# A change to a kernel

A Trainium2 kernel in raw Bass for eight cores. Each change is traced through the code before it is run; then its result is given, and at the end why.

## The inputs

From the reference program:

~~~python
D_MODEL = 1024
BATCH = 4
SEQ = 4096
DEPTH = 1
MEM_LEN = 256
HEAD_DIM = 64
N_ATTN_HEADS = 8
ATTN_WIDTH = N_ATTN_HEADS * HEAD_DIM
CONV_WIDTH = D_MODEL - ATTN_WIDTH
MIX_WIDTH = ATTN_WIDTH + CONV_WIDTH
IN_PROJ_COLS = 3 * ATTN_WIDTH + 3 * CONV_WIDTH
DILATED_PATTERNS = ((128, 1), (512, 4), (2048, 16))
SEQ_PAD_MULT = max(w for w, _ in DILATED_PATTERNS)
N_BUCKETS = 32
BUCKET_MAX_EXACT = N_BUCKETS // 2
BUCKET_MAX_DISTANCE = 2048
SHORT_CONV_K = 3
FFN_CONV_K = 3
D_FF = 2816
N_MEM_HEADS = 4
MEM_HEAD_DIM = D_MODEL // N_MEM_HEADS
EPS = 1e-6
def setup_inputs(seed: int = 0) -> dict:
    key = jax.random.key(seed)
    ks = iter(jax.random.split(key, 32))
    f32 = jnp.float32
    L = DEPTH
    def dense(shape, fan_in):
        return jax.random.normal(next(ks), shape, f32) * fan_in ** -0.5
    def gain(shape):
        return 1.0 + 0.02 * jax.random.normal(next(ks), shape, f32)
    return {
        "x": jax.random.normal(next(ks), (BATCH, SEQ, D_MODEL), f32),
        "mem": jax.random.normal(next(ks), (BATCH, MEM_LEN, D_MODEL), f32),
        "rel_bias": 0.2 * jax.random.normal(next(ks), (N_ATTN_HEADS, N_BUCKETS), f32),
        "g_mix": gain((L, D_MODEL)),
        "w_in": dense((L, D_MODEL, IN_PROJ_COLS), D_MODEL),
        "w_short_conv": dense((L, SHORT_CONV_K, CONV_WIDTH), SHORT_CONV_K),
        "g_attn_out": gain((L, ATTN_WIDTH)),
        "g_conv_out": gain((L, CONV_WIDTH)),
        "w_out": dense((L, MIX_WIDTH, D_MODEL), MIX_WIDTH),
        "g_xattn": gain((L, D_MODEL)),
        "g_mem": gain((L, D_MODEL)),
        "w_xq": dense((L, D_MODEL, D_MODEL), D_MODEL),
        "w_xk": dense((L, D_MODEL, D_MODEL), D_MODEL),
        "w_xv": dense((L, D_MODEL, D_MODEL), D_MODEL),
        "w_xo": dense((L, D_MODEL, D_MODEL), D_MODEL),
        "g_ffn": gain((L, D_MODEL)),
        "w_up": dense((L, D_MODEL, 2 * D_FF), D_MODEL),
        "w_ffn_conv": dense((L, FFN_CONV_K, 2 * D_FF), FFN_CONV_K),
        "b_ffn_conv": 0.02 * jax.random.normal(next(ks), (L, 2 * D_FF), f32),
        "w_down": dense((L, D_FF, D_MODEL), D_FF),
        "g_final": gain((D_MODEL,)),
    }
~~~

## The kernel

This version passes the check below. Parts that the changes do not touch are left out, as marked.

~~~python
import math
from contextlib import ExitStack
import numpy as np
import concourse.bass as bass
import concourse.mybir as mybir
from concourse.bass_utils import run_bass_kernel_spmd
F32, BF16 = mybir.dt.float32, mybir.dt.bfloat16
AF = mybir.ActivationFunctionType
ALU = mybir.AluOpType
P = 128
E0, NE = 2046, 2050
EB = [(0, 412), (412, 410), (822, 410), (1232, 410), (1642, 408)]
NEB, EBW = 5, 412
CTX = [(0, 256), (256, 384), (640, 384), (1024, 384), (1408, 384), (1792, 256)]
OWN = [(2036, 396), (2432, 384), (2816, 384), (3200, 384), (3584, 256), (3840, 256)]
MAXN = 396
NVST = 8
FBW, NFB = 410, 5
NPAIR, NSLOT = 22, 3
DOWN_ORDER = (3, 4, 5, 6, 7, 0, 1, 2)
EPS = 1e-6
NV = 240
C_GMIX, C_GX, C_GMEM, C_GFFN, C_GFIN, C_GATT, C_GCONV, C_WSC, C_WFC, C_BFC, C_FLAG, C_EPS, C_TINY = \
    0, 8, 16, 24, 32, 40, 44, 48, 60, 192, 236, 237, 238
SB0 = 16512
def cols(start, step, count):
    return slice(start, start + step * (count - 1) + 1, step)
class Eng:
    def __init__(self, e):
        self.e = e
        self.past = {}
    def wait_ge(self, sem, v):
        if v > self.past.get(sem.name, 0):
            self.e.wait_ge(sem, v)
            self.past[sem.name] = v
def build_program():
    nc = bass.Bass("TRN2", target_bir_lowering=False)
    def din(name, shape):
        return nc.dram_tensor(name, shape, F32, kind="ExternalInput").ap()
# ... lines 40 to 44 left out
    def din_w(name, shape):
        return din(name, shape).rearrange("(kc p) n -> p kc n", p=128)
# ... lines 47 to 54 left out
    yT = nc.dram_tensor("yT", [1024, 2048], F32, kind="ExternalOutput").ap().rearrange("(c p) t -> p c t", p=128)
    vscr = nc.dram_tensor("vscr", [4096, 512], BF16, kind="Internal").ap()
    stack = ExitStack()
    def sem(name):
        return stack.enter_context(nc.semaphore(name))
    def sb(name, off, ncols, dt=F32):
        return nc.alloc_sbuf_tensor_at(name, [128, ncols], dt, offset=SB0 + off).ap()
    def v3(ap, a):
        return ap.rearrange("p (a b) -> p a b", a=a)
    vecs = sb("vecs", 0, NV)
    ones = sb("ones", 960, 128, BF16)
    kT3 = v3(sb("kT", 1216, 4 * 4096, BF16), 4)
    convT3 = v3(sb("convT", 33984, 4 * NE, BF16), 4)
    qT_all = sb("qT", 50400, 4 * NE, BF16)
    qT = [qT_all[:, NE * (3 - hp):NE * (4 - hp)] for hp in range(4)]
    V1 = v3(sb("V1", 66816, 18 * 512, BF16), 144)
    kmT3 = v3(sb("kmT", 204640, 8 * 256, BF16), 8)
    vmT3 = v3(sb("vmT", 208736, 8 * 256, BF16), 8)
    G_V, G_K, G_Q, G_B, G_C, G_X = 0, 1, 2, 3, 4, 5
    W_COL = {G_V: 2, G_K: 1, G_Q: 0, G_B: 3, G_C: 4, G_X: 5}
    w_in3 = [v3(sb(f"w_in{g}", 85504 + 8192 * g, 8 * 512, BF16), 8) for g in range(6)]
    xs = [sb(f"xs{i}", 134656 + 12672 * i, 8 * MAXN) for i in range(2)]
    hN = [sb(f"hN{i}", (160000, 167424)[i], 8 * MAXN, BF16) for i in range(2)]
    vst = [sb(f"vst{i}", off, 512, BF16) for i, off in enumerate((166336, 173760, 174784, 199296, 200320, 201344, 202368, 203392))]
    c_sb = sb("c_sb", 175808, MAXN)
    ub = v3(sb("ub", 177408, 4 * 400), 4)
    t1 = sb("t1", 183808, MAXN)
    rstd1 = sb("rstd1", 185408, MAXN)
    wm3 = [v3(sb(f"wm{i}", 187008 + 4096 * i, 8 * 256, BF16), 8) for i in range(2)]
    memn = sb("memn", 195200, 8 * 256, BF16)
    memn3 = v3(memn, 8)
    V4 = v3(sb("V4", 85504, 22 * 512, BF16), 176)
    V16 = v3(sb("V16", 134656, 32 * 512, BF16), 256)
    tab = sb("tab", 192288, 24 * 256, BF16)
    xtab = sb("xtab", 132928, 80, BF16)
    e_sb = [sb(f"e_sb{i}", 167680 + 2048 * i, 1024, BF16) for i in range(4)]
    acc3 = [v3(sb(f"acc{i}", (108288, 175872)[i], 2 * NE), 2) for i in range(2)]
    flags = sb("flags", 133120, 64, BF16)
    attnT3 = kT3[:, :, 0:NE]
    xall3 = v3(sb("xres", 50400, 8 * NE), 8)
    mix3 = (convT3, attnT3)
    w_out3 = v3(sb("w_out_sb", 116032, 8 * 1024, BF16), 8)
    sqo3 = [v3(sb(f"sqo{h}", (5344, 198880)[h], 4 * EBW, BF16), 4) for h in range(2)]
    rso = [[sb(f"rso{h}{i}", (13536, 21728)[h] + 1664 * i, EBW) for i in range(2)] for h in range(2)]
    lno = [sb(f"lno{h}", 29920 + 1664 * h, EBW) for h in range(2)]
    w_xqT3 = v3(sb("w_xqT_sb", 134656, 8 * 1024, BF16), 8)
    w_xo3 = v3(sb("w_xo_sb", 151040, 8 * 1024, BF16), 8)
    A3 = v3(sb("xA", 175872, 8 * 1024, BF16), 8)
# ... lines 103 to 122 left out
    def act_of(j, q):
        return actp[2 * j + q // 11][:, q % 11, :]
    psall = stack.enter_context(nc.psum_tensor("psall", [128, 4096], F32))
    def bank(i, n, c0=0):
        return psall[:, i * 512 + c0:i * 512 + c0 + n]
    def vcol(c):
        return vecs[:, c:c + 1]
    d_vecs, d_x = sem("d_vecs"), [sem(f"d_x{i}") for i in range(2)]
    d_win = [sem(f"d_win{g}") for g in range(6)]
    d_wm = [sem(f"d_wm{i}") for i in range(2)]
    d_v16, d_v4, d_tab, d_xtab = sem("d_v16"), sem("d_v4"), sem("d_tab"), sem("d_xtab")
# ... lines 134 to 146 left out
    s_c1, s_u1, s_k1, s_cv1, s_halo = sem("csb_act"), sem("u_dve"), sem("convtap_dve"), sem("conv_dve"), sem("halo_dve")
    s_T, s_vini = sem("T_act"), sem("vinit_dve")
    s_qk, s_e, s_p, s_av, s_acc = sem("qk_pe"), sem("exp_act"), sem("p_dve"), sem("av_pe"), sem("acc_dve")
    s_aln, s_ard = sem("denln_act"), sem("denrec_act")
    s_attn, s_attn3 = sem("attn_pool"), sem("attn_dve")
# ... lines 152 to 163 left out
    BL = [("c", i) + CTX[i] for i in range(len(CTX))] + [("o", i) + OWN[i] for i in range(len(OWN))]
    NB, NC = len(BL), len(CTX)
    NL = list(range(NC + 1)) + ["m"] + list(range(NC + 1, NB))
    norm_no = {k: a + 1 for a, k in enumerate(NL)}
    def xin(k):
        a = norm_no[k] - 1
        n = 256 if k == "m" else BL[k][3]
        return xs[a % 2][:, 0:8 * n], d_x[a % 2], 16 * (a // 2 + 1)
    def normed(k):
        return memn if k == "m" else hN[k % 2][:, 0:8 * BL[k][3]]
    def tiles_of(j):
        kind, i, t0, n = BL[j]
        first = t0 if kind == "c" else (2048 if i == 0 else t0)
        return list(range(first // 128, (t0 + n) // 128))
    def order_of(j):
        kind, i, t0, n = BL[j]
        vs = [("V", t_) for t_ in tiles_of(j)]
        ks = [("K", oc) for oc in range(4)]
        if kind == "c":
            return [("sq", j + 1)] + vs + [("st", j + 1), ("ln", j + 1), ("h", j + 1)] + ks
        qs = [("Q", oc) for oc in range(4)]
        gs = [(what, oc) for oc in range(4) for what in "BCX"]
        if i == 0:
            return ([("sq", "m")] + vs + [("st", "m"), ("ln", "m"), ("h", "m")] + ks + [("sq", j + 1)] + qs
                    + [("st", j + 1), ("ln", j + 1), ("h", j + 1)] + gs)
        if j == NB - 1:
            return vs + ks + qs + gs
        m = [("M", 2 * (i - 1) + k) for k in range(2)]
        return [("sq", j + 1)] + vs + [("st", j + 1), ("ln", j + 1)] + m[0:1] + ks + [("h", j + 1)] + qs + m[1:2] + gs
    orders = [order_of(j) for j in range(NB)]
    pg_no, bank_no, ev_no = {}, {("st", 0): 0}, {}
    n_bank, n_ev = 1, {"act": 0, "dve": 0}
    for j, order in enumerate(orders):
        for what, k in order:
            if what == "st":
                bank_no["st", k] = n_bank % 8
                n_bank += 1
            elif what in ("V", "K", "Q", "B", "C", "X", "M"):
                pg_no[j, what, k] = len(pg_no) + 1
                bank_no[j, what, k] = n_bank % 8
                n_bank += 1
                if what in ("V", "K", "Q", "M"):
                    on = "dve" if what == "K" and BL[j][0] == "c" else "act"
                    n_ev[on] += 1
                    ev_no[j, what, k] = (on, n_ev[on])
    own_no = {j: BL[j][1] for j in range(NB) if BL[j][0] == "o"}
    vt_list = [(j, t_) for j in range(NB) for t_ in tiles_of(j)]
    vt_no = {t_: k for k, (j, t_) in enumerate(vt_list)}
    N_PG, N_CV = len(pg_no), 4 * len(OWN)
    def v_dst(t_):
        if t_ >= 14:
            return V1[:, 8 * (t_ - 14):8 * (t_ - 14) + 8, :]
        return v3(vst[t_ % NVST], 8)
    def stores_of(i):
        return len(range(i, 14, NVST))
    def v_tile(d, r, m0):
        if d == 1:
            return V1, 8 * (m0 // 128 - 14), m0 >= 2048
        if d == 4:
            return V4, 8 * (r - 2 if m0 == 256 else 2 + 4 * ((m0 - 384) // 128) + r), m0 >= 512
        return V16, 8 * (16 * (m0 // 128) + r), m0 >= 128
    def unit(d, r, m0, col, n, q0, o0, ostep):
        return dict(d=d, r=r, m0=m0, col=col, n=n, q0=r + d * q0 - E0, o0=o0, ostep=ostep)
    batches = []
    for hp in range(4):
        n_grp = 0
        for c in range(4):
            m = 512 + 128 * c
            u = [[unit(4, r, m, 0, 128, m, r, 4), unit(4, r, m - 128, 128, 128, m, r, 4)] for r in range(4)]
            m = 2048 + 512 * c
            u += [[unit(1, 0, m + 128 * i, 0, 256, m + 128 * i, 128 * i, 1)] for i in range(3)]
            u.append([unit(1, 0, m + 384, 0, 128, m + 384, 384, 1), unit(1, 0, m - 128, 128, 128, m, 0, 1)])
            for k in range(4):
                batches.append(dict(hp=hp, kind="c", no=c, di=1 - k // 2, units=u[2 * k:2 * k + 2], first=k == 0, last=k == 3))
# ... lines 238 to 242 left out
        u = [unit(1, 0, 1920, 0, 2, 2046, 0, 1), unit(1, 0, 1792, 2, 2, 2046, 0, 1)]
        for k, r in enumerate((2, 3)):
            u += [unit(4, r, 384, 4 + k, 1, 511, k, 1), unit(4, r, 256, 6 + k, 1, 511, k, 1)]
        u += [unit(16, 14 + k, 0, 8 + k, 1, 127, k, 1) for k in range(2)]
        batches.append(dict(hp=hp, kind="x", no=0, di=0, units=[u], first=True, last=True))
    n_grp = 0
    for b_ in batches:
        b_["grp"] = n_grp
        n_grp += b_["last"]
    N_BT, N_GR = len(batches), n_grp
    hp_end = [max(i for i, b_ in enumerate(batches) if b_["hp"] == hp) + 1 for hp in range(4)]
    hp_grp = [batches[hp_end[hp] - 1]["grp"] + 1 for hp in range(4)]
    def by_token(acc, k):
        x = acc[:, :, 2:NE].rearrange("p a (r n) -> p a n r", r=4)[:, :, 128 * k:128 * k + 128, :]
        return x[:, 0, :, :], x[:, 1, :, :]
# ... lines 258 to 261 left out
    N_UP = len(up_items)
# ... lines 263 to 271 left out
    def place(key):
        bank_no[key] = len(placed) % 8
        placed.append(key)
    placed = []
    def place_o(j):
        if j + 1 < NEB:
            for half in range(2):
                place(("ost", j + 1, half))
        for oc in range(8):
            place(("op", j, oc))
    def place_fold(what):
        for k in range(16):
            place((what, k))
# ... lines 285 to 321 left out
    def ps(key, n, c0=0):
        return bank(bank_no[key], n, c0)
    block = stack.enter_context(nc.Block())
    @block.tensor
    def _(t):
        pe = Eng(t)
        free = {}
        def take(b):
            if b in free:
                pe.wait_ge(*free[b])
            return b
        def run(out, pairs):
            for i, (lhsT, rhs) in enumerate(pairs):
                m = t.matmul(out, lhsT=lhsT, rhs=rhs, start=i == 0, stop=i == len(pairs) - 1)
            return m
        def sums(b, sq3, nch, n, done):
            run(bank(take(b), n), [(ones, sq3[:, c, 0:n]) for c in range(nch)]).then_inc(done, 1)
        pe.wait_ge(s_ones, 1)
        def stat1(k):
            n = 256 if k == "m" else BL[k][3]
            pe.wait_ge(s_sq1, norm_no[k])
            b = bank_no["st", k]
            sums(b, v3(normed(k), 8), 8, n, s_st1)
            free[b] = (s_ln1, norm_no[k])
        def group(j, what, k):
# ... lines 347 to 349 left out
            if what == "V":
                pe.wait_ge(d_win[G_V], 16)
                c0 = 128 * k - t0
                pairs, w = [(h3[:, kc, c0:c0 + 128], w_in3[G_V][:, kc, :]) for kc in range(8)], 512
            elif what == "M":
# ... lines 355 to 358 left out
                run(bank(b, 256), [(w3[:, kc, 0:128], memn3[:, kc, :]) for kc in range(8)])
                run(bank(b, 256, 256), [(w3[:, kc, 128:256], memn3[:, kc, :]) for kc in range(8)]).then_inc(s_pg1, 1)
                free[b] = (s_ea1, ev_no[j, what, k][1])
                return
            else:
                g = {"K": G_K, "Q": G_Q, "B": G_B, "C": G_C, "X": G_X}[what]
                c0 = max(0, {"K": 2048 if kind == "o" else 0, "Q": E0}.get(what, 0) - t0)
                w = n - c0
                pe.wait_ge(d_win[g], 16)
                pairs = [(w_in3[g][:, kc, k * 128:(k + 1) * 128], h3[:, kc, c0:n]) for kc in range(8)]
            run(bank(b, w), pairs).then_inc(s_pg1, 1)
            if what in ("V", "K", "Q"):
                e, v_ = ev_no[j, what, k]
                free[b] = (s_ea1, v_) if e == "act" else (s_ed1, v_)
            else:
                m = own_no[j] * 4 + k + 1
                free[b] = {"B": (s_cv1, m), "C": (s_c1, m), "X": (s_u1, m)}[what]
        stat1(0)
        for j in range(NB):
            pe.wait_ge(s_h1, norm_no[j])
            pe.wait_ge(s_h1p, norm_no[j])
            for what, k in orders[j]:
                if what == "st":
                    stat1(k)
                elif what in ("V", "K", "Q", "B", "C", "X", "M"):
                    group(j, what, k)
        def queries(bt, u):
            q = qT[bt["hp"]]
            if bt["kind"] == "x":
                return q[:, u["q0"]:u["q0"] + u["n"]]
            q, s = v3(q[:, 2:NE], 4), u["q0"] - 2
            if u["d"] == 1:
                return q[:, :, s // 4:(s + u["n"]) // 4].rearrange("p r (t n) -> p t r n", n=32)
            if u["d"] == 4:
                return q[:, u["r"], s // 4:s // 4 + 128]
            return q[:, u["r"] % 4, cols(u["r"] // 4, 4, 128)]
        def qk(n):
            bt = batches[n]
            pe.wait_ge(s_ea1, n_ev["act"])
            pe.wait_ge(s_ed1, n_ev["dve"])
            for h in range(2):
                take(2 * (n % 2) + h)
            for ui, us in enumerate(bt["units"]):
                for u in us:
                    k0 = u["r"] + u["d"] * u["m0"]
                    for h in range(2):
                        rows = slice(64 * h, 64 * h + 64)
                        m = t.matmul(bank(2 * (n % 2) + h, u["n"], 256 * ui + u["col"]),
                                     lhsT=kT3[rows, bt["hp"], cols(k0, u["d"], 128)],
                                     rhs=queries(bt, u)[rows], start=True, stop=True)
            m.then_inc(s_qk, 1)
            for h in range(2):
                free[2 * (n % 2) + h] = (s_e, n + 1)
        def out_cols(bt, o, u):
            if bt["kind"] != "c":
                return o[:, u["o0"]:u["o0"] + u["n"]]
            if u["d"] == 4:
                return o[:, 128 * u["r"]:128 * u["r"] + 128]
            return v3(o, 4)[:, :, u["o0"] // 4:(u["o0"] + u["n"]) // 4].rearrange("p r (t n) -> p t r n", n=32)
        def av(n):
            bt = batches[n]
            b0 = 4 + 2 * (bt["grp"] % 2)
            if bt["first"]:
                take(b0)
                take(b0 + 1)
            pe.wait_ge(s_p, n + 1)
            pe.wait_ge(s_vini, 1)
            w = 10 if bt["kind"] == "x" else 512
            p_ = e_sb[n % 4]
            opened = not bt["first"]
            for ui, us in enumerate(bt["units"]):
                for k, u in enumerate(us):
                    V, row, own = v_tile(u["d"], u["r"], u["m0"])
                    if u["d"] == 4:
                        pe.wait_ge(d_v4, 16 * 6)
                    if u["d"] == 16:
                        pe.wait_ge(d_v16, 32)
                    end = bt["last"] and ui == len(bt["units"]) - 1 and k == len(us) - 1
                    c0 = 256 * ui + u["col"]
                    for b in range(2):
                        for h in range(2):
                            one = ones[:, 0:64] if own else flags
                            m = t.matmul(out_cols(bt, bank(b0 + b, 512)[64 * h:64 * h + 64, :], u),
                                         lhsT=one if b else V[:, row + 2 * bt["hp"] + h, :],
                                         rhs=p_[:, w * h + c0:w * h + c0 + u["n"]], start=not opened, stop=end)
                    opened = True
            m.then_inc(s_av, 1)
            if bt["last"]:
                for h in range(2):
                    free[b0 + h] = (s_acc, bt["grp"] + 1)
        qk(0)
        qk(1)
# ... lines 451 to 456 left out
        def ostat(j):
            for half in range(2):
                pe.wait_ge(s_osq, 2 * j + half + 1)
                b = bank_no["ost", j, half]
                sums(b, sqo3[half], 4, EB[j][1], s_ost)
                free[b] = (s_oln, 2 * j + half + 1)
        def oproj(j):
            e0, n = EB[j]
            if j + 1 < NEB:
                ostat(j + 1)
            pe.wait_ge(s_mx, 2 * j + 2)
            pe.wait_ge(d_wout, 16)
            for oc in range(8):
                b = take(bank_no["op", j, oc])
                run(bank(b, n), [(w_out3[:, kc, oc * 128:(oc + 1) * 128], mix3[1 - kc // 4][:, kc % 4, e0:e0 + n])
                                 for kc in range(8)]).then_inc(s_og, 1)
                free[b] = (s_oadd, 8 * j + oc + 1)
        def folded(b, m):
            free[b] = (s_fea, m // 2 + 1) if m % 2 == 0 else (s_fed, m // 2 + 1)
        def fold_A():
            pe.wait_ge(d_wxq, 16)
            for k in range(16):
                b = take(bank_no["A", k])
                for h in range(2):
                    hd = 2 * (k % 2) + h
                    x = run(bank(b, 256, 256 * h), [(w_xqT3[:, 2 * hd + dc, 128 * (k // 2):128 * (k // 2) + 128], kmT3[:, 2 * hd + dc, :])
                                                    for dc in range(2)])
                x.then_inc(s_fold, 1)
                folded(b, k)
        def fold_B():
            pe.wait_ge(d_wxo, 16)
            for k in range(16):
                b = take(bank_no["B", k])
                hd, mt, c0 = k // 4, k // 2 % 2, 512 * (k % 2)
                run(bank(b, 512), [(vmT3[:, 2 * hd + dc, 128 * mt:128 * mt + 128], w_xo3[:, 2 * hd + dc, c0:c0 + 512])
                                   for dc in range(2)]).then_inc(s_fold, 1)
                folded(b, 16 + k)
        def xstat(j):
            pe.wait_ge(s_xsq, j + 1)
            b = bank_no["xst", j]
            sums(b, sq2, 8, EB[j][1], s_xst)
            free[b] = (s_xln, j + 1)
        def score(j, hd):
            n = EB[j][1]
            for mt in range(2):
                b = take(bank_no["sc", j, hd, mt])
                c0 = 256 * hd + 128 * mt
                run(bank(b, n), [(A3[:, kc, c0:c0 + 128], hq3[j % 2][:, kc, 0:n]) for kc in range(8)]).then_inc(s_sc, 1)
                free[b] = (s_xe, 8 * j + 2 * hd + mt + 1)
        def den(j, hd):
            n = EB[j][1]
            pe.wait_ge(s_xe, 8 * j + 2 * hd + 2)
            b = take(bank_no["dn", j, hd])
            run(bank(b, n), [(ones, pTx3[j % 2][:, 2 * hd + mt, 0:n]) for mt in range(2)]).then_inc(s_dn, 1)
            free[b] = (s_dln, 4 * j + hd + 1)
        def fstat(j):
            n = fblk[j][1] + 2
            pe.wait_ge(s_fsq, j + 1)
            b = bank_no["fst", j]
            sums(b, sqf3, 8, n, s_fst)
            free[b] = (s_fln, j + 1)
# ... lines 518 to 529 left out
        for j in range(NEB + 1):
# ... lines 531 to 543 left out
            for oc in range(8):
                b = take(bank_no["xo", j - 1, oc])
                run(bank(b, n), [(B3[:, k, oc * 128:(oc + 1) * 128], pTx3[(j - 1) % 2][:, k, 0:n]) for k in range(8)]).then_inc(s_xg, 1)
                free[b] = (s_xadd, 8 * (j - 1) + oc + 1)
                if oc == 0 and j < NEB:
# ... lines 549 to 551 left out
        for i, (q, j) in enumerate(up_items):
# ... lines 553 to 557 left out
            for half in range(2):
                b = take(bank_no["up", q, j, half])
                run(bank(b, n), [(wup3[q % NSLOT][:, 8 * half + kc, :], hf3[j][:, kc, 0:n]) for kc in range(8)]).then_inc(s_up, 1)
                free[b] = (s_tp2, 2 * i + half + 1)
        def zstat(m):
            j, oc = down_items[m]
            n = fblk[j][1]
            b = 6 + j % 2
            if m % 8 == 0:
                take(b)
            pe.wait_ge(s_zsq, m + 1)
            t.matmul(bank(b, n), lhsT=ones, rhs=sqz[oc][:, 0:n], start=m % 8 == 0, stop=m % 8 == 7).then_inc(s_zst, 1)
            if m % 8 == 7:
                free[b] = (s_zln, j + 1)
# ... lines 572 to 586 left out
    def _(a):
        act = Eng(a)
        def rstd(key, n, dim, ln, rs, ln_sem, ln_val, rs_sem):
            a.activation(out=ln[:, 0:n], in_=ps(key, n), func=AF.Ln, scale=1.0 / dim, bias=vcol(C_EPS)).then_inc(ln_sem, 1)
            act.wait_ge(ln_sem, ln_val)
            return a.activation(out=rs[:, 0:n], in_=ln[:, 0:n], func=AF.Exp, scale=-0.5).then_inc(rs_sem, 1)
        def sq_of(k):
            act.wait_ge(s_st1, norm_no[k] - 1)
            if k != "m" and k >= 2:
                act.wait_ge(s_pg1, max(pg_no[key] for key in pg_no if key[0] == k - 2))
            x, d, at = xin(k)
            act.wait_ge(d, at)
            a.activation(out=normed(k), in_=x, func=AF.Square).then_inc(s_sq1, 1)
        def ln_of(k):
            m = norm_no[k]
            act.wait_ge(d_vecs, 16)
            act.wait_ge(s_st1, m)
            act.wait_ge(s_h1, m - 1)
            act.wait_ge(s_h1p, m - 1)
            rstd(("st", k), 256 if k == "m" else BL[k][3], 1024.0, rstd1, rstd1, s_ln1, m, s_rs1)
        def evac(j, what, k):
            kind, i, t0, n = BL[j]
            act.wait_ge(s_pg1, pg_no[j, what, k])
            src = lambda w: ps((j, what, k), w)
            if what == "V":
                if NVST <= k < 14:
                    act.wait_ge(d_vst[k % NVST], 16 * (k // NVST))
                out, src_ = v_dst(k), v3(src(512), 8)
            elif what == "M" and k < 4:
                out, src_ = kmT3[:, 2 * k:2 * k + 2, :], v3(src(512), 2)
            elif what == "M":
                out, src_ = vmT3[:, 2 * (k - 4):2 * (k - 4) + 2, :], v3(src(512), 2)
            elif what == "K":
                c0 = max(t0, 2048 if kind == "o" else 0)
                out, src_ = kT3[:, k, c0:t0 + n], src(t0 + n - c0)
            else:
                c0, c1 = max(t0, 2048) - 2048, t0 + n - 2048
                src_ = ps((j, what, k), c1 - c0, 2 if i == 0 else 0).rearrange("p (n r) -> p r n", r=4)
                out = v3(qT[k][:, 2:NE], 4)[:, :, c0 // 4:c1 // 4]
                if i == 0:
                    a.activation(out=qT[k][:, 0:2], in_=src(2), func=AF.Copy)
            a.activation(out=out, in_=src_, func=AF.Copy).then_inc(s_ea1, 1)
        def table(hp):
            act.wait_ge(d_tab, 16)
            x = tab[:, 1536 * hp:1536 * (hp + 1)]
            a.activation(out=x, in_=x, func=AF.Exp).then_inc(s_T, 1)
        act.wait_ge(s_ones, 1)
        a.activation(out=rstd1[:, 0:1], in_=ones[:, 0:1], func=AF.Ln).then_inc(s_warm, 1)
        act.wait_ge(s_warm, 1)
        a.activation(out=rstd1[:, 0:1], in_=ones[:, 0:1], func=AF.Square).then_inc(s_warm, 1)
        act.wait_ge(s_warm, 2)
        sq_of(0)
        ln_of(0)
        for j in range(NB):
            n = BL[j][3]
            for what, k in orders[j]:
                if what == "sq":
                    sq_of(k)
                elif what == "ln":
                    ln_of(k)
                elif what == "C":
                    m = own_no[j] * 4 + k + 1
                    act.wait_ge(s_pg1, pg_no[j, what, k])
                    act.wait_ge(s_u1, m - 1)
                    a.activation(out=c_sb[:, 0:n], in_=ps((j, what, k), n), func=AF.Copy).then_inc(s_c1, 1)
                    if j == NB - 1:
                        table(k)
                elif what in ("V", "K", "Q", "M") and ev_no[j, what, k][0] == "act":
                    evac(j, what, k)
        act.wait_ge(d_xtab, 16)
        a.activation(out=xtab, in_=xtab, func=AF.Exp).then_inc(s_T, 1)
        def recip_of(hp, k):
            den = acc3[hp % 2][:, 1, :]
            act.wait_ge(s_acc, hp_grp[hp])
            part = v3(den[:, 2:NE], 4)[:, :, 128 * k:128 * k + 128]
            if k == 0:
                a.activation(out=den[:, 0:2], in_=den[:, 0:2], func=AF.Ln, bias=vcol(C_TINY))
            a.activation(out=part, in_=part, func=AF.Ln, bias=vcol(C_TINY)).then_inc(s_aln, 1)
            act.wait_ge(s_aln, 4 * hp + k + 1)
            if k == 0:
                a.activation(out=den[:, 0:2], in_=den[:, 0:2], func=AF.Exp, scale=-1.0)
            a.activation(out=part, in_=part, func=AF.Exp, scale=-1.0).then_inc(s_ard, 1)
        for hp in range(4):
            for n in range(0 if hp == 0 else hp_end[hp - 1], hp_end[hp]):
                bt = batches[n]
                act.wait_ge(s_qk, n + 1)
                if n >= 4:
                    act.wait_ge(s_av, n - 3)
                if n == 0:
                    act.wait_ge(s_pg1, N_PG)
                b0 = 2 * (n % 2)
                if bt["kind"] == "x":
                    a.activation(out=v3(e_sb[n % 4][:, 0:20], 2), in_=v3(psall[:, b0 * 512:b0 * 512 + 1024], 2)[:, :, 0:10],
                                 func=AF.Exp, scale=0.125).then_inc(s_e, 1)
                else:
                    a.activation(out=e_sb[n % 4], in_=psall[:, b0 * 512:b0 * 512 + 1024], func=AF.Exp, scale=0.125).then_inc(s_e, 1)
                if hp > 0 and 0 <= n - hp_end[hp - 1] - 3 < 4:
                    recip_of(hp - 1, n - hp_end[hp - 1] - 3)
        for k in range(4):
            recip_of(3, k)
        def onorm(j):
            e0, n = EB[j]
            for half in range(2):
                m = 2 * j + half
                if m == 1:
                    act.wait_ge(s_attn, 12)
                    act.wait_ge(s_attn3, 4)
                if j >= 1:
                    act.wait_ge(s_ost, m - 1)
                a.activation(out=sqo3[half][:, :, 0:n], in_=mix3[half][:, :, e0:e0 + n], func=AF.Square).then_inc(s_osq, 1)
            for half in range(2):
                m = 2 * j + half
# ... lines 699 to 704 left out
        def evac_A():
            for k in range(0, 16, 2):
                act.wait_ge(s_fold, k + 1)
                a.activation(out=A3[:, k // 2, 0:512], in_=ps(("A", k), 512), func=AF.Copy).then_inc(s_fea, 1)
        def evac_B():
            for k in range(0, 16, 2):
                act.wait_ge(s_fold, 16 + k + 1)
                a.activation(out=B3[:, k // 2, 0:512], in_=ps(("B", k), 512), func=AF.Copy).then_inc(s_fea, 1)
        def xsquare(j):
            e0, n = EB[j]
            act.wait_ge(s_oadd, 8 * j + 8)
            act.wait_ge(s_xst, j)
            a.activation(out=sq2[:, :, 0:n], in_=xall3[:, :, e0:e0 + n], func=AF.Square).then_inc(s_xsq, 1)
        def xrstd(j):
            act.wait_ge(s_xst, j + 1)
            if j >= 1:
                act.wait_ge(s_xrs, j)
                act.wait_ge(s_hq, j)
            rstd(("xst", j), EB[j][1], 1024.0, lnx, rsx, s_xln, j + 1, s_xrs)
        def xexp(j, hd):
            n = EB[j][1]
            for mt in range(2):
                k = 2 * hd + mt
                act.wait_ge(s_sc, 8 * j + k + 1)
                if j >= 2:
                    act.wait_ge(s_xg, 8 * (j - 1))
                a.activation(out=pTx3[j % 2][:, k, 0:n], in_=ps(("sc", j, hd, mt), n), func=AF.Exp, scale=1.0 / 16.0).then_inc(s_xe, 1)
        def xrec(j, hd):
            n, m = EB[j][1], 4 * j + hd
            act.wait_ge(s_dn, m + 1)
            if j >= 1:
                act.wait_ge(s_ph, m - 3)
            rd = rdx3[:, hd, 0:n]
            a.activation(out=rd, in_=ps(("dn", j, hd), n), func=AF.Ln).then_inc(s_dln, 1)
            act.wait_ge(s_dln, m + 1)
            a.activation(out=rd, in_=rd, func=AF.Exp, scale=-1.0).then_inc(s_drd, 1)
        def fsquare(j):
            f0, n = fblk[j]
            act.wait_ge(s_xadd, 8 * j + 8)
            act.wait_ge(s_fst, j)
            a.activation(out=sqf3[:, :, 0:n + 2], in_=xall3[:, :, f0:f0 + n + 2], func=AF.Square).then_inc(s_fsq, 1)
        def frstd(j):
            act.wait_ge(s_fst, j + 1)
            if j >= 1:
                act.wait_ge(s_frs, j)
                act.wait_ge(s_hf, j)
            rstd(("fst", j), fblk[j][1] + 2, 1024.0, lnf, rsf, s_fln, j + 1, s_frs)
# ... lines 752 to 778 left out
        def silu(i):
            n = fblk[up_items[i][1]][1]
            act.wait_ge(s_tp2, 2 * i + 1)
            a.activation(out=tg[i % 2][:, 0:n], in_=tg[i % 2][:, 0:n], func=AF.Silu).then_inc(s_si, 1)
        for i, (q, j) in enumerate(up_items):
            n = fblk[j][1]
# ... lines 785 to 796 left out
        for m, (j, oc) in enumerate(down_items):
# ... lines 798 to 801 left out
            if m >= 8:
                act.wait_ge(s_zst, m - 7)
            a.activation(out=sqz[oc][:, 0:n], in_=xall3[:, oc, 2 + f0:2 + f0 + n], func=AF.Square).then_inc(s_zsq, 1)
            if m >= 8 and m % 8 == 2:
                act.wait_ge(s_zst, 8 * j)
# ... lines 807 to 810 left out
    def _(v):
        dve = Eng(v)
        def scaled(out3, src3, nch, gain, rs):
            for c in range(nch):
                i = v.scalar_tensor_tensor(out=out3[:, c, :], in0=src3[:, c, :], scalar=vcol(gain + c), in1=rs,
                                           op0=ALU.mult, op1=ALU.mult)
            return i
# ... lines 818 to 820 left out
        for i in range(4):
            v.memset(ub[:, i, 0:2], 0.0).then_inc(s_u0, 1)
        def h_of(k):
            m = norm_no[k]
            n = 256 if k == "m" else BL[k][3]
            dve.wait_ge(s_rs1, m)
            x, d, at = xin(k)
            dve.wait_ge(d, at)
            scaled(v3(normed(k), 8), v3(x, 8), 6, C_GMEM if k == "m" else C_GMIX, rstd1[:, 0:n]).then_inc(s_h1, 1)
        def conv(j, oc):
            kind, i, t0, n = BL[j]
            m = own_no[j] * 4 + oc + 1
            u, wc = ub[:, oc, :], C_WSC + oc * 3
            if i > 0:
                np_ = OWN[i - 1][1]
# ... lines 836 to 839 left out
            dve.wait_ge(s_c1, m)
            v.tensor_tensor(out=u[:, 2:n + 2], in0=ps((j, "X", oc), n), in1=c_sb[:, 0:n], op=ALU.mult).then_inc(s_u1, 1)
            dve.wait_ge(s_u0, 4)
            dve.wait_ge(s_u1, m)
            dve.wait_ge(s_cv1, m - 1)
            l0 = max(0, E0 - t0)
            v.tensor_scalar(out=t1[:, l0:n], in0=u[:, l0:n], scalar1=vcol(wc), scalar2=None, op0=ALU.mult).then_inc(s_k1, 1)
            for k in (1, 2):
                dve.wait_ge(s_k1, 3 * (m - 1) + k)
                v.scalar_tensor_tensor(out=t1[:, l0:n], in0=u[:, l0 + k:n + k], scalar=vcol(wc + k), in1=t1[:, l0:n],
                                       op0=ALU.mult, op1=ALU.add).then_inc(s_k1, 1)
            dve.wait_ge(s_k1, 3 * m)
            v.tensor_tensor(out=convT3[:, oc, t0 + l0 - E0:t0 + n - E0], in0=t1[:, l0:n], in1=ps((j, "B", oc), n - l0, l0),
                            op=ALU.mult).then_inc(s_cv1, 1)
        h_of(0)
        for j in range(NB):
            kind, i, t0, n = BL[j]
            for what, k in orders[j]:
                if what == "h":
                    h_of(k)
                elif what == "K" and ev_no[j, what, k][0] == "dve":
                    dve.wait_ge(s_pg1, pg_no[j, what, k])
                    v.tensor_copy(out=kT3[:, k, t0:t0 + n], in_=ps((j, what, k), n)).then_inc(s_ed1, 1)
                elif what == "X":
                    conv(j, k)
        v.tensor_scalar(out=flags, in0=ones[:, 0:64], scalar1=vcol(C_FLAG), scalar2=None, op0=ALU.mult).then_inc(s_vini, 1)
        def gather(gr):
            bt = [b_ for b_ in batches if b_["grp"] == gr][-1]
            acc = acc3[bt["hp"] % 2]
            dve.wait_ge(s_av, batches.index(bt) + 1)
            b0 = 4 + 2 * (gr % 2)
            src = v3(psall[:, b0 * 512:b0 * 512 + 1024], 2)
            if bt["hp"] >= 2:
                dve.wait_ge(s_attn, 4 * (bt["hp"] - 1))
            if bt["kind"] == "x":
                x = v.tensor_copy(out=acc[:, :, 0:2], in_=src[:, :, 0:2])
            elif bt["kind"] == "c":
                o = acc[:, :, 2:NE].rearrange("p a (r n) -> p a r n", r=4)[:, :, :, 128 * bt["no"]:128 * bt["no"] + 128]
                x = v.tensor_copy(out=o, in_=src.rearrange("p a (r n) -> p a r n", r=4))
            else:
                o = acc[:, :, 2 + 512 * bt["no"]:514 + 512 * bt["no"]].rearrange("p a (n r) -> p a n r", r=4)
                dve.wait_ge(s_acc, hp_grp[bt["hp"]] - 5)
                x = v.tensor_tensor(out=o, in0=src.rearrange("p a (r n) -> p a n r", r=4), in1=o, op=ALU.add)
            x.then_inc(s_acc, 1)
        def weigh(n):
            bt = batches[n]
            p_ = e_sb[n % 4]
            dve.wait_ge(s_e, n + 1)
            if bt["kind"] == "x":
                dve.wait_ge(s_T, 5)
                v.tensor_tensor(out=p_[:, 0:20], in0=p_[:, 0:20], in1=xtab[:, 20 * bt["hp"]:20 * bt["hp"] + 20],
                                op=ALU.mult).then_inc(s_p, 1)
                return
            dve.wait_ge(s_T, bt["hp"] + 1)
            p4 = p_.rearrange("p (h u c) -> p h u c", h=2, u=2)
            t0 = (3 * bt["hp"] + bt["di"]) * 512
            t4 = v3(tab[:, t0:t0 + 512], 2).unsqueeze(2).broadcast_to([128, 2, 2, 256])
            v.tensor_tensor(out=p4, in0=p4, in1=t4, op=ALU.mult).then_inc(s_p, 1)
        due = {}
        for n, b_ in enumerate(batches):
            if b_["last"]:
                due.setdefault(n + 2, []).append(b_["grp"])
        for n in range(N_BT + 2):
            if n < N_BT:
                weigh(n)
            for gr in due.get(n, []):
                gather(gr)
        for k in range(4):
            dve.wait_ge(s_ard, 12 + k + 1)
# ... lines 909 to 912 left out
        def onorm(j):
            e0, n = EB[j]
            for half in range(2):
                dve.wait_ge(s_ors, 2 * j + half + 1)
                if half == 1:
                    dve.wait_ge(s_attn, 12)
                    dve.wait_ge(s_attn3, 4)
                part = mix3[half][:, :, e0:e0 + n]
                scaled(part, part, 4, (C_GCONV, C_GATT)[half], rso[half][j % 2][:, 0:n]).then_inc(s_mx, 1)
        def oadd(j):
            e0, n = EB[j]
            dve.wait_ge(d_xres[j], 16)
            for oc in range(8):
                dve.wait_ge(s_og, 8 * j + oc + 1)
                o = xall3[:, oc, e0:e0 + n]
                v.tensor_tensor(out=o, in0=ps(("op", j, oc), n), in1=o, op=ALU.add).then_inc(s_oadd, 1)
        def evac_A():
            for k in range(1, 16, 2):
                dve.wait_ge(s_fold, k + 1)
                v.tensor_copy(out=A3[:, k // 2, 512:1024], in_=ps(("A", k), 512)).then_inc(s_fed, 1)
        def evac_B():
            for k in range(1, 16, 2):
                dve.wait_ge(s_fold, 16 + k + 1)
                v.tensor_copy(out=B3[:, k // 2, 512:1024], in_=ps(("B", k), 512)).then_inc(s_fed, 1)
        def hq_of(j):
            e0, n = EB[j]
            dve.wait_ge(s_xrs, j + 1)
            dve.wait_ge(s_oadd, 8 * j + 8)
            if j == 0:
                dve.wait_ge(s_p, N_BT)
            if j >= 2:
                dve.wait_ge(s_sc, 8 * (j - 1))
            scaled(hq3[j % 2][:, :, 0:n], xall3[:, :, e0:e0 + n], 8, C_GX, rsx[:, 0:n]).then_inc(s_hq, 1)
        def pnorm(j, hd):
            n, m = EB[j][1], 4 * j + hd
            dve.wait_ge(s_drd, m + 1)
            p_ = pTx3[j % 2][:, 2 * hd:2 * hd + 2, 0:n]
            rd = rdx3[:, hd, 0:n].unsqueeze(1).broadcast_to([128, 2, n])
            v.tensor_tensor(out=p_, in0=p_, in1=rd, op=ALU.mult).then_inc(s_ph, 1)
        def xadd(j):
            e0, n = EB[j]
            for oc in range(8):
                dve.wait_ge(s_xg, 8 * j + oc + 1)
                o = xall3[:, oc, e0:e0 + n]
                v.tensor_tensor(out=o, in0=ps(("xo", j, oc), n), in1=o, op=ALU.add).then_inc(s_xadd, 1)
        def hf_of(j):
            f0, n = fblk[j]
            dve.wait_ge(s_frs, j + 1)
            dve.wait_ge(s_xadd, 8 * j + 8)
            x = scaled(hf3[j][:, :, 0:n + 2], xall3[:, :, f0:f0 + n + 2], 8, C_GFFN, rsf[:, 0:n + 2])
            if j > 0:
                x.then_inc(s_hf, 1)
                return
            x.then_inc(s_hf0, 1)
            dve.wait_ge(s_hf0, 1)
            v.tensor_scalar(out=hf3[0][:, :, 0:2], in0=hf3[0][:, :, 0:2], scalar1=vcol(C_FLAG), scalar2=None,
                            op0=ALU.mult).then_inc(s_hf, 1)
# ... lines 970 to 1006 left out
        def znorm(j):
            f0, n = fblk[j]
            dve.wait_ge(s_zrs, j + 1)
            dve.wait_ge(s_zsq, 8 * j + 8)
            for oc in range(8):
                o = xall3[:, oc, 2 + f0:2 + f0 + n]
                v.scalar_tensor_tensor(out=o, in0=o, scalar=vcol(C_GFIN + oc), in1=rsz[j][:, 0:n], op0=ALU.mult,
                                       op1=ALU.mult).then_inc(s_z, 1)
        for m, (j, oc) in enumerate(down_items):
            f0, n = fblk[j]
            dve.wait_ge(s_dg, m + 1)
# ... lines 1018 to 1023 left out
    def _(g):
        pool = Eng(g)
        def load_w(k):
            c0 = 512 * W_COL[k]
            g.dma_start(out=w_in3[k], in_=w_in_d[:, :, c0:c0 + 512]).then_inc(d_win[k], 16)
        def load_m(k):
            src = w_xk_d if k < 4 else w_xv_d
            g.dma_start(out=wm3[k % 2], in_=src[:, :, 256 * (k % 4):256 * (k % 4 + 1)]).then_inc(d_wm[k % 2], 16)
        def h_of(k):
            m = norm_no[k]
            n = 256 if k == "m" else BL[k][3]
            pool.wait_ge(d_vecs, 16)
            x, d, at = xin(k)
            pool.wait_ge(d, at)
            pool.wait_ge(s_sq1, m)
            o3, x3 = v3(normed(k), 8)[:, 6:8, :], v3(x, 8)[:, 6:8, :]
            for c in range(2):
                g.tensor_scalar(out=x3[:, c, :], in0=x3[:, c, :], scalar1=vcol((C_GMEM if k == "m" else C_GMIX) + 6 + c),
                                scalar2=None, op0=ALU.mult).then_inc(s_g1, 1)
            pool.wait_ge(s_rs1, m)
            pool.wait_ge(s_g1, 2 * m)
            rs = rstd1[:, 0:n].unsqueeze(1).broadcast_to([128, 2, n])
            g.tensor_tensor(out=o3, in0=x3, in1=rs, op=ALU.mult).then_inc(s_h1p, 1)
        m_no = sorted((pg_no[key], key[2]) for key in pg_no if key[1] == "M")
        load_w(G_V)
        load_w(G_K)
        h_of(0)
        for j in range(NB):
            for what, k in orders[j]:
                if what == "h":
                    h_of(k)
                    if k in (2, 3, 4, 5):
                        load_w((G_Q, G_B, G_C, G_X)[k - 2])
                    if k == "m":
                        load_m(0)
                        load_m(1)
                elif what == "M" and k + 2 < 8:
                    pool.wait_ge(s_pg1, m_no[k][0])
                    load_m(k + 2)
        pool.wait_ge(s_pg1, m_no[-1][0])
        g.dma_start(out=tab, in_=tbh).then_inc(d_tab, 16)
        pool.wait_ge(s_pg1, N_PG)
        g.dma_start(out=xtab, in_=xtb).then_inc(d_xtab, 16)
        def finish(hp):
            acc = acc3[hp % 2]
            for k in range(4):
                pool.wait_ge(s_ard, 4 * hp + k + 1)
                if k == 0:
                    g.tensor_tensor(out=attnT3[:, hp, 0:2], in0=acc[:, 0, 0:2], in1=acc[:, 1, 0:2], op=ALU.mult)
                num, rec = by_token(acc, k)
                g.tensor_tensor(out=v3(attnT3[:, hp, 2 + 512 * k:514 + 512 * k], 128), in0=num, in1=rec, op=ALU.mult).then_inc(s_attn, 1)
        for hp in range(3):
            finish(hp)
        pool.wait_ge(s_attn, 12)
        g.dma_start(out=w_out3, in_=w_out_d).then_inc(d_wout, 16)
        pool.wait_ge(s_av, N_BT)
        g.dma_start(out=w_xqT3, in_=w_xqT_d).then_inc(d_wxq, 16)
        g.dma_start(out=w_xo3, in_=w_xo_d).then_inc(d_wxo, 16)
        def load_pair(q):
            g.dma_start(out=wup3[q % NSLOT], in_=w_up_d[:, q, :].rearrange("p (a b) -> p a b", a=16)).then_inc(d_wup[q % NSLOT], 16)
        def load_down(oc):
            g.dma_start(out=wdn3[oc], in_=w_down_d[:, oc, :].rearrange("p (a b) -> p a b", a=NPAIR)).then_inc(d_wdn[oc], 16)
        pool.wait_ge(s_og, 8 * NEB)
        pool.wait_ge(s_mx, 2 * NEB)
        for q in range(NSLOT):
            load_pair(q)
        for i, (q, j) in enumerate(up_items):
            n = fblk[j][1]
            pool.wait_ge(s_si, i + 1)
            pool.wait_ge(s_tp2, 2 * i + 2)
            pool.wait_ge(s_xg, 8 * NEB)
            g.tensor_tensor(out=act_of(j, q)[:, 0:n], in0=tg[i % 2][:, 0:n], in1=tv[i % 2][:, 0:n], op=ALU.mult).then_inc(s_ab, 1)
            if j == NFB - 1 and q + NSLOT < NPAIR:
                load_pair(q + NSLOT)
            for oc in wdn_turn:
                if wdn_after[oc] == i + 1:
                    load_down(oc)
    @block.sync
    def _(sy):
        sp = Eng(sy)
        def load_x(k):
            out, d, at = xin(k)
            if norm_no[k] > 2:
                sp.wait_ge(s_h1, norm_no[k] - 2)
                sp.wait_ge(s_h1p, norm_no[k] - 2)
            src = memT if k == "m" else xT[:, :, BL[k][2]:BL[k][2] + BL[k][3]]
            sy.dma_start(out=v3(out, 8), in_=src).then_inc(d, 16)
        load_x(0)
        sy.dma_start(out=vecs, in_=vecs_d[:, :]).then_inc(d_vecs, 16)
        load_x(1)
        load_x(2)
        for j in range(NB):
            for what, k in orders[j]:
                if what == "h" and norm_no[k] + 2 <= len(NL):
                    load_x(NL[norm_no[k] + 1])
                elif what == "V":
                    sp.wait_ge(s_ea1, ev_no[j, what, k][1])
                    done = d_vst[k % NVST] if k < 14 else d_vctx if k < 16 else d_vown
                    sy.dma_start(out=vscr[128 * k:128 * k + 128, :], in_=v_dst(k)).then_inc(done, 16)
            if j == NB - 2:
                sp.wait_ge(s_h1, NB + 1)
                sp.wait_ge(s_h1p, NB + 1)
                for i in range(NVST):
                    sp.wait_ge(d_vst[i], 16 * stores_of(i))
                sp.wait_ge(d_vctx, 32)
                sy.dma_start(out=V16[:, 0:128, :], in_=vscr[0:2048, :].rearrange("(p r) c -> p (r c)", r=16)).then_inc(d_v16, 16)
        sp.wait_ge(d_vown, 16 * 16)
        sp.wait_ge(s_pg1, pg_no[NB - 1, "Q", 3])
        for k in range(5):
            src = vscr[4 * (384 + 128 * k):4 * (512 + 128 * k), :].rearrange("(p r) c -> p (r c)", r=4)
# ... lines 1134 to 1137 left out
        sy.dma_start(out=V16[:, 128:256, :], in_=vscr[2048:4096, :].rearrange("(p r) c -> p (r c)", r=16)).then_inc(d_v16, 16)
        sp.wait_ge(s_av, N_BT)
        sp.wait_ge(s_attn, 12)
        for j, (e0, n) in enumerate(EB):
            sy.dma_start(out=xall3[:, :, e0:e0 + n], in_=xT[:, :, E0 + e0:E0 + e0 + n]).then_inc(d_xres[j], 16)
        for j, (f0, n) in enumerate(fblk):
            for c in range(0, 8, 2):
                sp.wait_ge(s_z, 8 * j + c + 2)
                sy.dma_start(out=yT[:, c:c + 2, f0:f0 + n], in_=xall3[:, c:c + 2, 2 + f0:2 + f0 + n]).then_inc(d_y, 16)
        sp.wait_ge(d_y, 16 * 4 * NFB)
    stack.close()
    return nc
def _t5_bucket_np(dist):
    dist = np.asarray(dist)
    d = np.maximum(dist, 1).astype(np.float32)
    large = 16 + (np.log(d / np.float32(16)) / np.float32(math.log(2048 / 16)) * np.float32(16)).astype(np.int32)
    large = np.minimum(large, 31)
    return np.where(dist < 16, dist, large)
# ... lines 1156 to 1170 left out
def _chunkcols(v):
    return np.asarray(v, np.float32).reshape(-1, 128).T
_CACHE = {}
# ... lines 1174 to 1200 left out
    for core in cores:
# ... lines 1202 to 1210 left out
        m.update(xT=xTl, memT=np.ascontiguousarray(mem[b].T), vecs=v)
        in_maps.append(m)
    return in_maps
def kernel(**inputs):
    if "nc" not in _CACHE:
        _CACHE["nc"] = build_program()
    nc = _CACHE["nc"]
    in_maps = make_in_maps(**inputs)
    res = run_bass_kernel_spmd(nc, in_maps, core_ids=list(range(8)))
    out = np.empty((4, 4096, 1024), np.float32)
    for core in range(8):
        b, half = core // 2, core % 2
        out[b, half * 2048:(half + 1) * 2048, :] = res.results[core]["yT"].T
    return out
~~~

## The check

Each version is built for the chip and then run in the instruction-level simulator with its race detector on. The run must end, and the outputs must be finite and agree with the reference within bounds. A version can fail by a data race, a semaphore race, a deadlock, NaN or inf, wrong values, a read of memory that it has not written, or a refusal by the build. The simulator fills memory that was never written with NaN and refuses most reads of bytes that still belong to an earlier tile.

## Change 1, to the kernel above

~~~diff
--- before.py
+++ after.py
@@ -75,13 +75,13 @@
     w_in3 = [v3(sb(f"w_in{g}", 85504 + 8192 * g, 8 * 512, BF16), 8) for g in range(6)]
     xs = [sb(f"xs{i}", 134656 + 12672 * i, 8 * MAXN) for i in range(2)]
     hN = [sb(f"hN{i}", (160000, 167424)[i], 8 * MAXN, BF16) for i in range(2)]
-    vst = [sb(f"vst{i}", off, 512, BF16) for i, off in enumerate((166336, 173760, 174784, 199296, 200320, 201344, 202368, 203392))]
-    c_sb = sb("c_sb", 175808, MAXN)
-    ub = v3(sb("ub", 177408, 4 * 400), 4)
-    t1 = sb("t1", 183808, MAXN)
-    rstd1 = sb("rstd1", 185408, MAXN)
-    wm3 = [v3(sb(f"wm{i}", 187008 + 4096 * i, 8 * 256, BF16), 8) for i in range(2)]
-    memn = sb("memn", 195200, 8 * 256, BF16)
+    vst = [sb(f"vst{i}", off, 512, BF16) for i, off in enumerate((166336, 173760, 174784, 199360, 200384, 201408, 202432, 203456))]
+    c_sb = sb("c_sb", 175872, MAXN)
+    ub = v3(sb("ub", 177472, 4 * 400), 4)
+    t1 = sb("t1", 183872, MAXN)
+    rstd1 = sb("rstd1", 185472, MAXN)
+    wm3 = [v3(sb(f"wm{i}", 187072 + 4096 * i, 8 * 256, BF16), 8) for i in range(2)]
+    memn = sb("memn", 195264, 8 * 256, BF16)
     memn3 = v3(memn, 8)
     V4 = v3(sb("V4", 85504, 22 * 512, BF16), 176)
     V16 = v3(sb("V16", 134656, 32 * 512, BF16), 256)
@@ -180,7 +180,7 @@
         vs = [("V", t_) for t_ in tiles_of(j)]
         ks = [("K", oc) for oc in range(4)]
         if kind == "c":
-            return [("sq", j + 1)] + vs + [("st", j + 1), ("ln", j + 1), ("h", j + 1)] + ks
+            return [("sq", j + 1)] + vs[0:2] + [("st", j + 1), ("ln", j + 1), ("h", j + 1)] + vs[2:] + ks
         qs = [("Q", oc) for oc in range(4)]
         gs = [(what, oc) for oc in range(4) for what in "BCX"]
         if i == 0:
@@ -216,6 +216,8 @@
         return v3(vst[t_ % NVST], 8)
     def stores_of(i):
         return len(range(i, 14, NVST))
+    S_BANK = [b for b in range(8) if b // 2 not in {bank_no[NB - 1, what, 3] // 2 for what in "BCX"}][0:4]
+    O_BANK = [b for b in range(8) if b not in S_BANK]
     def v_tile(d, r, m0):
         if d == 1:
             return V1, 8 * (m0 // 128 - 14), m0 >= 2048
@@ -397,18 +399,18 @@
             pe.wait_ge(s_ea1, n_ev["act"])
             pe.wait_ge(s_ed1, n_ev["dve"])
             for h in range(2):
-                take(2 * (n % 2) + h)
+                take(S_BANK[2 * (n % 2) + h])
             for ui, us in enumerate(bt["units"]):
                 for u in us:
                     k0 = u["r"] + u["d"] * u["m0"]
                     for h in range(2):
                         rows = slice(64 * h, 64 * h + 64)
-                        m = t.matmul(bank(2 * (n % 2) + h, u["n"], 256 * ui + u["col"]),
+                        m = t.matmul(bank(S_BANK[2 * (n % 2) + h], u["n"], 256 * ui + u["col"]),
                                      lhsT=kT3[rows, bt["hp"], cols(k0, u["d"], 128)],
                                      rhs=queries(bt, u)[rows], start=True, stop=True)
             m.then_inc(s_qk, 1)
             for h in range(2):
-                free[2 * (n % 2) + h] = (s_e, n + 1)
+                free[S_BANK[2 * (n % 2) + h]] = (s_e, n + 1)
         def out_cols(bt, o, u):
             if bt["kind"] != "c":
                 return o[:, u["o0"]:u["o0"] + u["n"]]
@@ -417,7 +419,7 @@
             return v3(o, 4)[:, :, u["o0"] // 4:(u["o0"] + u["n"]) // 4].rearrange("p r (t n) -> p t r n", n=32)
         def av(n):
             bt = batches[n]
-            b0 = 4 + 2 * (bt["grp"] % 2)
+            b0 = O_BANK[2 * (bt["grp"] % 2)]
             if bt["first"]:
                 take(b0)
                 take(b0 + 1)
@@ -653,8 +655,6 @@
                         table(k)
                 elif what in ("V", "K", "Q", "M") and ev_no[j, what, k][0] == "act":
                     evac(j, what, k)
-        act.wait_ge(d_xtab, 16)
-        a.activation(out=xtab, in_=xtab, func=AF.Exp).then_inc(s_T, 1)
         def recip_of(hp, k):
             den = acc3[hp % 2][:, 1, :]
             act.wait_ge(s_acc, hp_grp[hp])
@@ -674,7 +674,10 @@
                     act.wait_ge(s_av, n - 3)
                 if n == 0:
                     act.wait_ge(s_pg1, N_PG)
-                b0 = 2 * (n % 2)
+                b0 = S_BANK[2 * (n % 2)]
+                if n == 8:
+                    act.wait_ge(d_xtab, 16)
+                    a.activation(out=xtab, in_=xtab, func=AF.Exp).then_inc(s_T, 1)
                 if bt["kind"] == "x":
                     a.activation(out=v3(e_sb[n % 4][:, 0:20], 2), in_=v3(psall[:, b0 * 512:b0 * 512 + 1024], 2)[:, :, 0:10],
                                  func=AF.Exp, scale=0.125).then_inc(s_e, 1)
@@ -867,7 +870,7 @@
             bt = [b_ for b_ in batches if b_["grp"] == gr][-1]
             acc = acc3[bt["hp"] % 2]
             dve.wait_ge(s_av, batches.index(bt) + 1)
-            b0 = 4 + 2 * (gr % 2)
+            b0 = O_BANK[2 * (gr % 2)]
             src = v3(psall[:, b0 * 512:b0 * 512 + 1024], 2)
             if bt["hp"] >= 2:
                 dve.wait_ge(s_attn, 4 * (bt["hp"] - 1))
@@ -1046,14 +1049,17 @@
             g.tensor_tensor(out=o3, in0=x3, in1=rs, op=ALU.mult).then_inc(s_h1p, 1)
         m_no = sorted((pg_no[key], key[2]) for key in pg_no if key[1] == "M")
         load_w(G_V)
+        pool.wait_ge(d_win[G_V], 16)
         load_w(G_K)
         h_of(0)
+        pool.wait_ge(d_win[G_K], 16)
+        load_w(G_Q)
         for j in range(NB):
             for what, k in orders[j]:
                 if what == "h":
                     h_of(k)
-                    if k in (2, 3, 4, 5):
-                        load_w((G_Q, G_B, G_C, G_X)[k - 2])
+                    if k in (2, 3, 4):
+                        load_w((G_B, G_C, G_X)[k - 2])
                     if k == "m":
                         load_m(0)
                         load_m(1)
@@ -1110,6 +1116,7 @@
             sy.dma_start(out=v3(out, 8), in_=src).then_inc(d, 16)
         load_x(0)
         sy.dma_start(out=vecs, in_=vecs_d[:, :]).then_inc(d_vecs, 16)
+        sp.wait_ge(d_x[0], 16)
         load_x(1)
         load_x(2)
         for j in range(NB):
~~~

### Trace

1. The diff, hunk by hunk.
 - SBUF offsets: `c_sb`, `ub`, `t1`, `rstd1`, `wm3`, `memn` and `vst[3..7]` move up 64 bytes.
 - `order_of`, kind "c": the third V tile now comes after `st`, `ln`, `h`. This alters bank numbers.
 - `S_BANK`/`O_BANK`: new PSUM bank lists.
 - `qk`, `av`, the exp loop, `gather`: banks come from those lists.
 - ACT: the `xtab` Exp (fifth `s_T` increment) moves from before batch 0 to batch 8.
 - Pool: waits on `d_win[G_V]` and `d_win[G_K]` are added; G_Q loads after `h_of(0)`, and G_B, G_C, G_X at h of 2, 3, 4.
 - SP: `sp.wait_ge(d_x[0], 16)` before `load_x(1)`.

2. Offsets in bytes. `vst[2]` ends at 175808. `c_sb` runs 175872–177456, `ub` 177472–183872, `t1` 183872–185456, `rstd1` 185472–187056, `wm0` 187072–191168, `wm1` 191168–195264, `memn` 195264–199360. `vst[3]` starts at 199360 and `vst[7]` ends at 204480, below `kmT3` at 204640. Nothing overlaps inside the stage, and every start is a multiple of 4.

3. Overlaps with later buffers. `e_sb[3]` is 173824–175872. The old `c_sb` at 175808 shared 64 bytes with it; the new one shares none. `acc3[1]` is 175872–192272 and now holds all of `c_sb`, `ub`, `t1`, `rstd1`, `wm0`. Its first writer is the hp 1 `gather` on DVE, after `s_av`, and PE reached that after all first-stage groups. DVE itself read `c_sb`, `ub`, `t1`. `tab` (192288–204576) covered `memn` and `vst[3..7]` before and covers them now; its load still waits for the last M group.
 Is a store out of `vst` ordered ahead of the `tab` load? Pool waits on no `d_vst` in either version. SP issued those stores ahead of x loads for later blocks, but issue order alone does not complete them; the Trainium skill's DMA page says two DMAs on one queue are not ordered in completion. The last store out of `vst` (tile 13) is issued in block 4, though, and the last M group is in block 10, many loads later. The exposure has the same bytes in kind and no removed wait, so it stays a small residual risk.

4. The new order. For j=1: `sq 2, V2, V3, st 2, ln 2, h 2, V4, K0..3`. PE's `st 2` needs `s_sq1`, which ACT raises ahead of its V evacuations. ACT's `ln 2` needs `s_st1 >= 3`, `s_h1 >= 2`, `s_h1p >= 2`, all from earlier items. PE and ACT walk the same list, so a bank needed by item p is released by item p-8, already behind it. j=0 and j=5 have two tiles, so `vs[2:]` is empty there.

5. SP under the new order. At j=1 it stores V2 and V3, then `load_x(4)` waits for `s_h1 >= 3`, and then V4 is stored. Could ACT be stuck on a store that SP has not issued? Evacuating tile 10 (j=3) waits `d_vst[2] >= 16`, from tile 2's store at j=1. Tile 13 (j=4) waits on tile 5's store at j=2. Both lie in earlier blocks, and h of the next block needs only the x and `vecs` loads, issued earlier, ACT's Square and `ln`, PE statistics, and DVE/Pool work ahead of the third tile. No cycle.

6. Is `hN` overwritten too early? The Square into `hN[k % 2]` waits for the maximum `pg_no` of block k-2, recomputed from the new order, so the displaced V tile is included. `rstd1` is guarded by `s_h1` and `s_h1p` at m-1. Those lines close it.

7. Bank numbers at the end of stage one. After `st 0` the items count 7 (j=0), 32 (j=1..4), 7 (j=5), 25 (j=6), 78 (j=7..9), 25 (j=10), 22 (j=11), together 196. So X3 is number 196, bank 4; C3 is 195, bank 3; B3 is 194, bank 2. Excluded pairs are {1, 2}. `S_BANK = [0,1,6,7]`, `O_BANK = [2,3,4,5]`. Score bases are 0 and 6, output bases 2 and 4; each base and its successor are adjacent, so `psall[:, b0*512:b0*512+1024]` reads the right pair and ends by column 4096.

8. Do all users agree? `qk` writes S_BANK[0..1] or [2..3]; exp reads base `S_BANK[2*(n%2)]`; `av` writes b0 and b0+1; `gather` reads `O_BANK[2*(gr%2)]`. The `free` entries use the same numbers. Batch 0 takes bank 0, last held by C2 (`s_c1`), and bank 1, X2 (`s_u1`). Batch 1 takes 6 (X1) and 7 (B2, `s_cv1`). `av` takes 2, 3, 4, 5, held by B3, C3, X3, C1. All have `free` pairs matching their reader. The PSUM page says two engines must not meet in one bank and quadrant; these waits keep them apart.

9. Hand-over to later phases. `oproj`, `ostat` and the folds call `take`, which follows `free` whatever the assignment. Score banks leave with `(s_e, n+1)`, output banks with `(s_acc, grp+1)`; both come from work that depends only on earlier PE instructions. Lines 451–456 are not visible, but the printed `qk` and `av` carry their own waits.

10. The moved `xtab` Exp. `table(0..3)` raises `s_T` to 4 in block 11; the Exp at n=8 makes 5. The sole consumer is `dve.wait_ge(s_T, 5)` for kind "x", appended after 16 "c" batches per hp, so at n >= 16. DVE's earlier batches of hp 0 need only `s_T >= 1`. ACT waits at n=8 for `d_xtab`, issued by Pool after `s_pg1 >= N_PG`, before any `finish`. No cycle, and n=8 happens once, in hp 0.

11. Was an order lost with the removed early `d_xtab` wait? Batch 0's exp keeps `act.wait_ge(s_pg1, N_PG)`, so `e_sb` over `hN[1]` follows all PE reads, and through them the Pool and DVE writes. `e_sb[2]` shares 173760–173824 with `vst[1]`, whose tile 9 store is read by DMA. The removed wait ran through Pool, which never waited on `d_vst` and whose waits on `d_x` ACT makes too; the `e_sb` addresses are unaltered, and that store was issued in block 3. The removed `c_sb` overlap leaves fewer bytes exposed than before.

12. Pool and SP waits. Pool waits only for its own issued loads. `h_of(0)` starts later but is still reached; SP's `load_x(2)` waits for it. All six `w_in` loads are issued: V, K, Q up front, then B, C, X at h 2, 3, 4; k equal to "m" matches none. G_Q's bytes have no earlier owner, and PE still waits `d_win[g] >= 16`. `d_x[0]` reaches 16 from `load_x(0)` alone, since the next increment needs `load_x(2)`, issued after this wait.

13. Weighing. The riskiest new access is attention using banks 6 and 7 for scores and 2 to 5 for outputs; `take` with matching `free` entries closes it. The reordered third V tile is closed by the recomputed `pg_no` maximum. What remains is the store-versus-overwrite exposure of steps 3 and 11, which this diff does not enlarge. The forecast is a pass.

Verdict before the run: it passes the check (chance of passing: 88 in 100).

### Result

The version passed the check. It also gave the right result on a Trainium2 chip.

## Why change 1 passed

A near version failed with a data race:

~~~text
RaceCondition: Single-core race (core 0)
WRITE(e_sb3_83) without proper synchronization with prior op READ(c_sb_69) which is DVE instruction #243, but this WRITE is only synchronized with DVE instructions through #241.
Prior Instruction I-11418 : DVE TensorTensor out=[dt.float32@ub_70_set+1202:[[1600, 128], [1, 256]]] in=[dt.float32@psall_set+2048:[[4096, 128], [1, 256]], dt.float32@c_sb_69_set:[[396, 128], [1, 256]]] op=AluOpType.mult  update:S[u_dve]++1
Current Instruction I-9354 : ACT Activation out=[dt.bfloat16@e_sb3_83_set:[[1024, 128], [1, 1024]]] in=[dt.float32@psall_set+3072:[[4096, 128], [1, 1024]], 0, 0.125, 0] func=ActivationFunctionType.Exp  update:S[exp_act]++1
~~~

From that version to this one:

~~~diff
--- before.py
+++ after.py
@@ -76,11 +76,11 @@
     xs = [sb(f"xs{i}", 134656 + 12672 * i, 8 * MAXN) for i in range(2)]
     hN = [sb(f"hN{i}", (160000, 167424)[i], 8 * MAXN, BF16) for i in range(2)]
-    vst = [sb(f"vst{i}", off, 512, BF16) for i, off in enumerate((166336, 173760, 174784, 199296, 200320, 201344, 202368, 203392))]
-    c_sb = sb("c_sb", 175808, MAXN)
-    ub = v3(sb("ub", 177408, 4 * 400), 4)
-    t1 = sb("t1", 183808, MAXN)
-    rstd1 = sb("rstd1", 185408, MAXN)
-    wm3 = [v3(sb(f"wm{i}", 187008 + 4096 * i, 8 * 256, BF16), 8) for i in range(2)]
-    memn = sb("memn", 195200, 8 * 256, BF16)
+    vst = [sb(f"vst{i}", off, 512, BF16) for i, off in enumerate((166336, 173760, 174784, 199360, 200384, 201408, 202432, 203456))]
+    c_sb = sb("c_sb", 175872, MAXN)
+    ub = v3(sb("ub", 177472, 4 * 400), 4)
+    t1 = sb("t1", 183872, MAXN)
+    rstd1 = sb("rstd1", 185472, MAXN)
+    wm3 = [v3(sb(f"wm{i}", 187072 + 4096 * i, 8 * 256, BF16), 8) for i in range(2)]
+    memn = sb("memn", 195264, 8 * 256, BF16)
     memn3 = v3(memn, 8)
     V4 = v3(sb("V4", 85504, 22 * 512, BF16), 176)
~~~

The place most likely to break is the Exp of batch 3. It writes `e_sb[3]`, bytes 173824 to 175872. At its old offset 175808, `c_sb` shared the last 64 of them.

The original kernel allowed that overlap. There `qk(1)` took banks 2 and 3, and bank 2's last tenant was B3, whose `free` entry is `(s_cv1, 24)`. The score matmuls from batch 1 on, and through `s_qk` the Exp of batch 3, therefore followed the last conv.

`S_BANK = [0,1,6,7]` skips those banks. Banks 0, 1, 6 and 7 last held C2, X2, X1 and B2, so the strongest DVE wait left is B2's `s_cv1` at 23. Bank 2 is now first taken by `av(0)`, and by the message nothing orders that ahead of this Exp.

The near version's message fits. The Exp reads `psall_set+3072`, bank 6, and is synchronized with DVE only through #241, likely B2's final multiply. The read of `c_sb` by the last X multiply is #243. The rule, two accesses to shared bytes, one of them a write, without proper synchronization between them, comes from the message; the overlap comes from the offsets.

`c_sb = sb("c_sb", 175872, MAXN)` starts where `e_sb[3]` ends, so no order is needed.

The trace in hindsight. The forecast was right. Step 3 decided it: "the new one shares none", recounted as 175872 against 175872. The offsets, the 196 items and the bank lists recount correctly.

The reasoning is incomplete. Steps 7 and 8 found the new score banks and their tenants but never noted that the Exp lost B3's `s_cv1` at 24. Step 13 named PSUM banks as the riskiest access; the near run shows it was the SBUF bytes of `c_sb`. Step 11 overlooked that `e_sb[3]` also covers the rest of `vst[1]` and all of `vst[2]`.

Step 9 leans on the left-out lines 451–456. The detector raised nothing on the store-versus-overwrite doubt of steps 3 and 11; one right chip run does not prove that order.

To carry over. When a change moves matmul outputs to other PSUM banks, list the last tenant of each old bank and the semaphore its `free` entry waited on, then check whether any overlapping SBUF buffers relied on that wait.
